# A change to a kernel

A Trainium2 kernel in raw Bass. Each change is traced through the code before it is run; then its result is given, and at the end why.

## The inputs

From the reference program:

~~~python
D_MODEL = 1024
BATCH = 1
SEQ = 256
DEPTH = 2
N_A_LAYERS = DEPTH // 2
N_B_LAYERS = DEPTH - N_A_LAYERS
CHUNK = 128
GMLP_WIDTH = 2 * D_MODEL
GMLP_GROUPS = 16
GMLP_GROUP_DIM = GMLP_WIDTH // GMLP_GROUPS
N_HEADS = 16
HEAD_DIM = D_MODEL // N_HEADS
Q_BLOCK = 128
FFN_HIDDEN = -(-8 * D_MODEL // (3 * 256)) * 256
EPS = 1e-6
CHUNK_2 = 64
HEAD_DIM_2 = 64
ROPE_THETA = 10000.0
D_FF = 2816
DSA_Q_BLOCK = 32
A_HEADS = D_MODEL // (4 * HEAD_DIM_2)
A_VDIM = 2 * HEAD_DIM_2
B_HEADS = D_MODEL // (2 * HEAD_DIM_2)
IDX_HEADS = 8
IDX_DIM = 32
TOPK_MAX = 256
C_HEADS = D_MODEL // HEAD_DIM_2
C_LEFT_CHUNKS = 8
MAX_REL = 256
REL_TABLE = MAX_REL + CHUNK_2
MIX_WIDTH = A_HEADS * A_VDIM + B_HEADS * HEAD_DIM_2
EVEN_SIZES = (2 * A_HEADS * HEAD_DIM_2, 2 * A_HEADS * HEAD_DIM_2, A_HEADS * A_VDIM,
              B_HEADS * HEAD_DIM_2, B_HEADS * HEAD_DIM_2, B_HEADS * HEAD_DIM_2,
              IDX_HEADS * IDX_DIM, IDX_DIM, IDX_HEADS)
EVEN_PROJ = sum(EVEN_SIZES)
def setup_inputs(seed=0):
    out = dict(first_inputs(seed))
    for name, value in second_inputs(seed + 1).items():
        if name != "x":
            out[name + "_2"] = value
    return out
def setup_inputs(seed=0):
    import zlib
    import numpy as np
    out = dict(_drawn_inputs(seed))
    spreads = {}
    factors = {'a_b_in': 5.176,
     'a_ln_g': 4.747,
     'a_ln_b': 52.954,
     'kv_ada_b': 2.995,
     'k_norm_g': 4.038,
     'b_q_norm_g': 3.518,
     'even_subln_2': 60.931,
     'odd_rel_bias_2': 5.204,
     'norm_g_2': 2.816}
    for name, (base, spread) in spreads.items():
        noise = np.random.default_rng([zlib.crc32(name.encode()), seed]).standard_normal(out[name].shape)
        drawn = base * np.exp(spread * noise) if base else spread * noise
        out[name] = __import__('jax').numpy.asarray(drawn.astype(out[name].dtype))
    for name, factor in factors.items():
        out[name] = (out[name] * factor).astype(out[name].dtype)
    return out
~~~

## The kernel

This version passes the check below. Parts that the changes do not touch are left out, as marked.

~~~python
from contextlib import ExitStack
import numpy as np
import concourse.bass as bass
from concourse import mybir
F32 = mybir.dt.float32
F32R = mybir.dt.float32r
ALU = mybir.AluOpType
ACT = mybir.ActivationFunctionType
AX_X = mybir.AxisListType.X
D = 1024
T = 256
F = 2816
EPS = 1e-6
BIG = 3e38
GONE = -3.3e38
LAMBDA_INIT = 0.8 - 0.6
MAXC = 2048
NRAW, NW = 5, 3
def cols(c0, n=512):
    return [("w", c0, c0 + n)]
def projections():
    out = []
    def add(name, src, lead, kt, groups):
        out.append((name, kt, [[(src, lead, g)] if isinstance(g, list) else g for g in groups]))
    def split(c0, n):
        return [cols(c0 + 512 * i) for i in range(n)]
    def ffn(tag, gate, up, down, lead):
        (gs, g0), (us, u0) = gate, up
        groups = []
        for i in range(5):
            groups += [((gs, lead, cols(g0 + 512 * i)),), ((us, lead, cols(u0 + 512 * i)),)]
        groups.append(((gs, lead, cols(g0 + 2560, 256)), (us, lead, cols(u0 + 2560, 256))))
        add("gu" + tag, None, None, 8, groups)
        add("dn" + tag, down, lead, 22, split(0, 2))
# ... lines 35 to 56 left out
    return out
def width(parts):
    return sum(p[1] if p[0] == "zero" else p[2] - p[1] for _, _, g in parts for p in g)
def k_pieces(kt):
    n = -(-kt // 4)
    base, more = divmod(kt, n)
    out, at = [], 0
    for i in range(n):
        k = base + (i < more)
        out.append((at, k))
        at += k
    return out
def stream():
    main = []
    for name, kt, groups in projections():
        for gi, parts in enumerate(groups):
            parts = list(parts)
            for k0, k in k_pieces(kt) if width(parts) > 128 else [(0, kt)]:
                main.append(("mm", parts, k0, k, width(parts), (name, gi)))
    ada = []
    for c in range(24):
        ada.append(("ada", [("ada_w", (0,), cols(256 * c, 256))], 0, 8, 256, c))
    for c in range(12):
        ada.append(("ada", [("ada_w", (1,), cols(256 * c, 256))], 0, 8, 256, 24 + c))
        if c < 8:
            ada.append(("ada", [("kv_ada_w", (), cols(256 * c, 256))], 0, 8, 256, 48 + c))
    for c in range(12, 24):
        ada.append(("ada", [("ada_w", (1,), cols(256 * c, 256))], 0, 8, 256, 24 + c))
    items = ada[:8]
    ada = ada[8:]
    for i, m in enumerate(main):
        items.append(m)
        if i % 3 and ada:
            items.append(ada.pop(0))
    assert not ada
    out, off = [], 0
    for kind, parts, k0, k, n, tag in items:
        out.append((kind, off, parts, k0, k, n, tag))
        off += 128 * k * n
    return out, off
COLS = [("c", 8), ("ada_b", 96), ("kv_ada_b", 16), ("pre_mix_g", 16), ("post_mix_g", 16),
        ("pre_ffn_g", 16), ("post_ffn_g", 16), ("kv_norm_g", 8), ("a_b_u", 16), ("a_ln_g", 16),
        ("a_ln_b", 16), ("norm_g", 96), ("subln", 1), ("q_norm", 1), ("k_norm", 1), ("b_f", 1), ("lam", 4)]
COL, NCOL = {}, 0
# ... lines 101 to 103 left out
CSTS = [("ident", 128), ("ones", 128), ("bd64", 128), ("rot64", 128), ("rot32", 128), ("cos64", 256),
        ("sin64", 256), ("cos32", 256), ("sin32", 256), ("causal", 256), ("chunk", 256), ("tri", 128)]
CST, NCST = {}, 0
# ... lines 107 to 111 left out
    def rot(d):
        m = np.zeros((128, 128), np.float32)
        for i in range(128):
            low = i % d < d // 2
            m[i + d // 2 if low else i - d // 2, i] = -1.0 if low else 1.0
        return m
    def rope(d):
        inv = np.float32(10000.0) ** (-np.arange(0, d, 2, dtype=np.float32) / np.float32(d))
        ang = np.arange(T, dtype=np.float32)[None, :] * inv.astype(np.float32)[:, None]
        rows = p % (d // 2)
        return np.cos(ang).astype(np.float32)[rows], np.sin(ang).astype(np.float32)[rows]
# ... lines 123 to 131 left out
class Engine:
    def __init__(self, name, sem):
        self.name, self.sem = name, sem
        self.n = 0
        self.queue = []
        self.waited = {}
    def wait(self, tokens):
# ... lines 139 to 150 left out
        for s, v in need.items():
            if v > self.waited.get(s, 0):
                self.waited[s] = v
                self.queue.append(("wait", s, v))
    def op(self, fn, after=(), sig=True):
        self.wait(list(after))
        if not sig:
            self.queue.append(("op", fn, None, 0))
            return None
        self.n += 1
        self.queue.append(("op", fn, self.sem, 1))
        return (self.sem, self.n)
    def dma(self, fn, slot, after=()):
        self.wait(list(after))
        slot.count += 16
        self.queue.append(("op", fn, slot.sem, 16))
        return (slot.sem, slot.count)
    def play(self, eng):
        for x in self.queue:
            if x[0] == "wait":
                eng.wait_ge(x[1], x[2])
            else:
                ins = x[1](eng)
                if x[2] is not None:
                    ins.then_inc(x[2], x[3])
class Slot:
    def __init__(self, ap, sem=None):
        self.ap, self.sem, self.count, self.free = ap, sem, 0, []
class Ring:
    def __init__(self, slots):
        self.slots, self.i = slots, 0
    def take(self):
        s = self.slots[self.i % len(self.slots)]
        self.i += 1
        return s
def build(nc, w_d, col_d, cst_d, x_d, row_d, bs_d, ws_d, rel_d, out_d):
    ctx = ExitStack()
    with ctx:
        def sem(name):
            return ctx.enter_context(nc.semaphore(name))
        base = nc.sbuf_base
        total = (nc.sbuf_usable_end - base) // 32 * 32 - 32
        ctx.enter_context(nc.sbuf_tensor("arena", [128, total // 4], F32))
        base = (base + 31) // 32 * 32
        at = [0]
        def place(name, shape, dt, off):
            return nc.alloc_sbuf_tensor_at(name, shape, dt, offset=base + off)
        def area(nbytes):
            off = at[0]
            at[0] += (nbytes + 31) // 32 * 32
            assert at[0] <= total, (at[0], total)
            return off
        def sb(name, shape, dt=F32):
            n = 4
            for s in shape[1:]:
                n *= s
            return place(name, shape, dt, area(n))
        raw = [Slot(sb(f"raw{i}", [128, MAXC]), sem(f"s_raw{i}")) for i in range(NRAW)]
        whr = [Slot(sb(f"wh{i}", [128, MAXC], F32R)) for i in range(NW)]
        wlr = [Slot(sb(f"wl{i}", [128, MAXC], F32R)) for i in range(NW)]
        x = sb("x", [128, 8, T])
        hh = Slot(sb("hh", [128, 8, T], F32R))
        hl = Slot(sb("hl", [128, 8, T], F32R))
        ta = Ring([Slot(sb(f"ta{i}", [128, 4, T])) for i in range(2)])
        tb = Ring([Slot(sb(f"tb{i}", [128, 4, T])) for i in range(2)])
        big = area(2 * 22 * T * 4)
        hidh = Slot(place("hidh", [128, 22, T], F32R, big))
        hidl = Slot(place("hidl", [128, 22, T], F32R, big + 22 * T * 4))
        side = area(16384)
        cst = sb("cst", [128, NCST])
        col = sb("col", [128, NCOL])
        mod = sb("mod", [128, 112])
        cact = sb("cact", [128, 8])
        der = sb("der", [128, 10, 8])
        eps = sb("eps", [128, 1])
        red = Ring([Slot(sb(f"red{i}", [128, T])) for i in range(2)])
        rsq = sb("rsq", [128, T])
        rs = Slot(sb("rs", [128, T]))
        small = sb("small", [128, 64])
        def C(name):
            o, w = CST[name]
            return cst[:, o:o + w]
        def colat(name, i=0):
            return col[:, COL[name] + i:COL[name] + i + 1]
        ident, ones = C("ident"), C("ones")
        pst = [ctx.enter_context(nc.psum_tensor(f"pp{i}", [128, 2, 512], F32)) for i in range(4)]
        banks = [Slot(pst[i // 2][:, i % 2, :]) for i in range(8)]
        class Pair:
            def __init__(self, i):
                self.t = pst[i]
                self.b = (banks[2 * i], banks[2 * i + 1])
                self.tiles = self.t[:, :, :].rearrange("p b (m t) -> p (b m) t", t=T)
                self.rows = self.t[:, :, :]
            def free(self):
                return [self.b[0].free, self.b[1].free]
            def release(self, tok):
                self.b[0].free = [tok]
                self.b[1].free = [tok]
        pairs = Ring([Pair(0), Pair(1), Pair(2)])
        misc = Ring([banks[6], banks[7]])
        sp = Engine("sp", sem("s_sp"))
        act = Engine("act", sem("s_act"))
        dve = Engine("dve", sem("s_dve"))
        pe = Engine("pe", sem("s_pe"))
        pool = Engine("pool", sem("s_pool"))
        load_slot = {}
        def load(name, dst, src, after=()):
            s = Slot(None, sem("s_ld_" + name))
            load_slot[name] = pool.dma(lambda e: e.dma_start(dst, src), s, after)
            return load_slot[name]
        t_col = load("col", col[:, :], col_d)
        t_cst = load("cst", cst[:, :], cst_d)
        t_x = load("x", x[:, :, :], x_d.rearrange("(k p) t -> p k t", p=128))
        v = place("v", [128, 2, 2048], F32, big)
        wsT = place("wsT", [128, 16, 128], F32, big + 16384)
        bsb = place("bsb", [128, 16, 128], F32, big + 24576)
        binr = place("binr", [128, 2048], F32, big + 32768)
        t_ws = load("ws", wsT[:, :, :], ws_d.rearrange("s (g t) -> s g t", g=16))
        t_bin = load("bin", binr[:, :], row_d.partition_broadcast(128))
        t_bs = load("bs", bsb[:, :, :].rearrange("p g t -> p (g t)"), bs_d.partition_broadcast(128))
        t_eps = pool.op(lambda e: e.memset(eps[:, :], EPS))
        items, _ = stream()
        state = {"dma": 0, "prep": 0, "use": 0}
        landed, ready, freed = {}, {}, set()
        def start_loads(upto):
            while state["dma"] < min(upto, len(items)):
                i = state["dma"]
                if i >= NRAW and i - NRAW not in freed:
                    return
                kind, off, parts, k0, kt, n, tag = items[i]
                s = raw[i % NRAW]
                src = w_d[off:off + 128 * kt * n].rearrange("(p f) -> p f", p=128)
                landed[i] = sp.dma(lambda e, d=s.ap[:, 0:kt * n], src=src: e.dma_start(d, src), s, s.free)
                state["dma"] += 1
        mm_index = {}
        count = 0
        for i, it in enumerate(items):
            if it[0] == "mm":
                mm_index[i] = count
                count += 1
        def prepare(upto):
            while state["prep"] < min(upto, len(items)):
                i = state["prep"]
                kind, off, parts, k0, kt, n, tag = items[i]
                if kind == "mm":
                    s = raw[i % NRAW]
                    j = mm_index[i]
                    h, l = whr[j % NW], wlr[j % NW]
                    w = kt * n
                    th = act.op(lambda e, o=h.ap[:, 0:w], a=s.ap[:, 0:w]: e.activation(o, a, ACT.Copy),
                                [landed[i], h.free])
                    tl = dve.op(lambda e, o=l.ap[:, 0:w], a=s.ap[:, 0:w], b=h.ap[:, 0:w]:
                                e.tensor_tensor(o, a, b, ALU.subtract), [landed[i], th, l.free])
                    s.free = [th, tl]
                    ready[i] = (th, tl)
                    freed.add(i)
                    start_loads(i + NRAW + 1)
                state["prep"] += 1
        start_loads(NRAW)
        def mm(out, lhsT, rhs, start, stop, after=(), sig=False, **kw):
            return pe.op(lambda e: e.matmul(out, lhsT, rhs, start=start, stop=stop, skip_group_check=True, **kw),
                         after, sig)
        def transpose(out, in_, idn, after=(), sig=False):
            return pe.op(lambda e: e.transpose(out, in_, idn), after, sig)
        def activation(out, in_, func, after=(), **kw):
            return act.op(lambda e: e.activation(out, in_, func, **kw), after)
        def tt(out, a, b, op, after=()):
            return dve.op(lambda e: e.tensor_tensor(out, a, b, op), after)
        def stt(out, a, s, b, op0, op1, after=()):
            return dve.op(lambda e: e.scalar_tensor_tensor(out=out, in0=a, scalar=s, in1=b, op0=op0, op1=op1), after)
        def ts(out, a, s1, s2, op0, op1=None, after=()):
            if op1 is None:
                return dve.op(lambda e: e.tensor_scalar(out, a, s1, s2, op0), after)
            return dve.op(lambda e: e.tensor_scalar(out, a, s1, s2, op0, op1), after)
        t_cact = activation(cact[:, :], col[:, 0:8], ACT.Silu, [t_col])
        mod_tok = {}
        def ada_piece(i):
            kind, off, parts, k0, kt, n, c = items[i]
            s = raw[i % NRAW]
            w = s.ap[:, 0:2048].rearrange("p (k n) -> p k n", k=8)
            b = misc.take()
            for m in range(2):
                for k in range(8):
                    t = mm(b.ap[:, m:m + 1], w[:, k, m * 128:(m + 1) * 128], cact[:, k:k + 1], k == 0, k == 7,
                           [landed[i], t_cact, b.free] if m == 0 and k == 0 else (), sig=(m == 1 and k == 7))
            s.free = [t]
            freed.add(i)
            start_loads(i + NRAW + 1)
            bias = col[:, COL["ada_b"] + 2 * c:COL["ada_b"] + 2 * c + 2]
            b.free = [tt(mod[:, 2 * c:2 * c + 2], b.ap[:, 0:2], bias, ALU.add, [t])]
            mod_tok[c // 4] = b.free[0]
        def next_piece():
            while items[state["use"]][0] == "ada":
                i = state["use"]
                ada_piece(i)
                state["use"] += 1
                state["prep"] = max(state["prep"], state["use"])
            i = state["use"]
            j, seen = i, 0
            while j < len(items) and seen < 3:
                seen += items[j][0] == "mm"
                j += 1
            prepare(j)
            state["use"] += 1
            return i
        def group(name, gi, xh, xl, xtok, mode, pair=None):
            pair = pair or pairs.take()
            done = 0
            ktot = None
            while True:
                i = next_piece()
                kind, off, parts, k0, kt, n, tag = items[i]
                assert tag == (name, gi), (tag, name, gi)
                j = mm_index[i]
                last = i + 1 >= len(items) or all(
                    items[q][6] != tag or items[q][0] != "mm" for q in range(i + 1, min(i + 4, len(items))))
                wh = whr[j % NW].ap[:, 0:kt * n].rearrange("p (k n) -> p k n", k=kt)
                wl = wlr[j % NW].ap[:, 0:kt * n].rearrange("p (k n) -> p k n", k=kt)
                th, tl = ready[i]
                nm = n // 128 if mode == "T" else 2
                first = k0 == 0
                for m in range(nm):
                    if mode == "T":
                        out = pair.tiles[:, m, :]
                        fresh = first and m % 2 == 0
                    else:
                        out = pair.rows[:, m, 0:n]
                        fresh = first
                    for k in range(kt):
                        for q, xx in enumerate((xh, xl)):
                            a = [th, xtok[k0 + k][q]]
                            if first and k == 0 and q == 0:
                                a.append(pair.free())
                            xa = xx[:, k0 + k, :]
                            if mode == "T":
                                lh, rh = wh[:, k, m * 128:(m + 1) * 128], xa
                            else:
                                lh, rh = xa[:, m * 128:(m + 1) * 128], wh[:, k, :]
                            t = mm(out, lh, rh, fresh and k == 0 and q == 0, False, a,
                                   sig=(m == nm - 1 and k == kt - 1 and q == 1))
                whr[j % NW].free = [t, tl]
                for m in range(nm):
                    out = pair.tiles[:, m, :] if mode == "T" else pair.rows[:, m, 0:n]
                    for k in range(kt):
                        xa = xh[:, k0 + k, :]
                        if mode == "T":
                            lh, rh = wl[:, k, m * 128:(m + 1) * 128], xa
                        else:
                            lh, rh = xa[:, m * 128:(m + 1) * 128], wl[:, k, :]
                        t = mm(out, lh, rh, False, last and k == kt - 1, [tl],
                               sig=(m == nm - 1 and k == kt - 1))
                wlr[j % NW].free = [t]
                if last:
                    return pair, t
        def split(dsth, dstl, src, after, waitfree=()):
            th = activation(dsth, src, ACT.Copy, [after, waitfree])
            tl = tt(dstl, src, dsth, ALU.subtract, [th, after])
            return th, tl
        def stats(parts, n_feat):
            b = misc.take()
            for i, (src, toks) in enumerate(parts):
                a, r = ta.take(), red.take()
                t = activation(a.ap[:, :, :], src, ACT.Square, [toks, a.free])
                t = dve.op(lambda e, o=r.ap[:, :], s=a.ap[:, :, :].rearrange("p k t -> p t k"):
                           e.tensor_reduce(o, s, AX_X, ALU.add), [t, r.free])
                a.free = [t]
                tm = mm(b.ap[:, 0:T], ones, r.ap[:, :], i == 0, i == len(parts) - 1,
                        [t, t_cst, b.free if i == 0 else None], sig=True)
                r.free = [tm]
            t = activation(rsq[:, :], b.ap[:, 0:T], ACT.Sqrt, [tm, t_eps, state.get("rsq")],
                           bias=eps[:, 0:1], scale=1.0 / n_feat)
            b.free = [t]
            t = dve.op(lambda e: e.reciprocal(rs.ap[:, :], rsq[:, :]), [t, rs.free])
            state["rsq"] = t
            return t
        def bc4(ap, n=4):
            return ap.unsqueeze(1).to_broadcast([128, n, ap.shape[-1]])
        x_tok = [t_x, t_x]
        def make_h(acols, bcols, t_rs, after):
            toks = []
            last = None
            for m in range(8):
                if m % 4 == 0:
                    s = tb.take()
                o = s.ap[:, m % 4, :]
                t = stt(o, x[:, m, :], acols[:, m:m + 1], rs.ap[:, :], ALU.mult, ALU.mult,
                        [x_tok[m // 4], t_rs, after, s.free if m % 4 == 0 else None])
                if bcols is None:
                    th = activation(hh.ap[:, m, :], o, ACT.Copy, [t, hh.free])
                    tl = tt(hl.ap[:, m, :], o, hh.ap[:, m, :], ALU.subtract, [th, hl.free])
                else:
                    th = activation(hh.ap[:, m, :], o, ACT.Identity, [t, hh.free, after], bias=bcols[:, m:m + 1])
                    tl = stt(hl.ap[:, m, :], o, bcols[:, m:m + 1], hh.ap[:, m, :], ALU.add, ALU.subtract,
                             [th, hl.free])
                toks.append((th, tl))
                if m % 4 == 3:
                    s.free = [tl]
            rs.free = [tl]
            return toks
        def residual(outs, scols, after):
            t_rs = stats([(p.tiles[:, :, :], [t]) for p, t in outs], D)
            for half, (p, t0) in enumerate(outs):
                s = tb.take()
                for m in range(4):
                    t = stt(s.ap[:, m, :], p.tiles[:, m, :], scols[:, 4 * half + m:4 * half + m + 1], rs.ap[:, :],
                            ALU.mult, ALU.mult, [t0, t_rs, after, s.free if m == 0 else None])
                p.release(t)
                xa = x[:, 4 * half:4 * half + 4, :]
                t = tt(xa, xa, s.ap[:, :, :], ALU.add, [t, x_tok])
                s.free = [t]
                x_tok[half] = t
            rs.free = [t]
        def x_stats():
            return stats([(x[:, 4 * i:4 * i + 4, :], [x_tok[i]]) for i in range(2)], D)
        def both(name, xh, xl, xtok, mode="T"):
            return [group(name, g, xh, xl, xtok, mode) for g in range(2)]
        def modcols(sec):
            return mod[:, 8 * sec:8 * sec + 8]
        def pcols(name, i):
            return col[:, COL[name] + 8 * i:COL[name] + 8 * i + 8]
        ndr = [0]
        def scaled(gains, sec, add_one):
            o = der[:, ndr[0] % 10, :]
            ndr[0] += 1
            t = stt(o, modcols(sec), 1.0 if add_one else 0.0, gains, ALU.add, ALU.mult, [mod_tok[sec], t_col])
            return o, t
        def swiglu(tag, toks):
            name = "gu" + tag
            ht = []
            hidh.free, hidl.free = [hidh.free], [hidl.free]
            for i in range(6):
                nt = 4 if i < 5 else 2
                if i < 5:
                    pg, tg = group(name, 2 * i, hh.ap, hl.ap, toks, "T")
                    g_ps = pg.tiles[:, :, :]
                else:
                    pg, tg = group(name, 10, hh.ap, hl.ap, toks, "T")
                    g_ps = pg.tiles[:, 0:2, :]
                a = ta.take()
                t = activation(a.ap[:, 0:nt, :], g_ps, ACT.Silu, [tg, a.free])
                if i < 5:
                    pg.release(t)
                    pu, tu = group(name, 2 * i + 1, hh.ap, hl.ap, toks, "T")
                    u_ps = pu.tiles[:, :, :]
                else:
                    pu, tu = pg, tg
                    u_ps = pg.tiles[:, 2:4, :]
                s = tb.take()
                t = tt(s.ap[:, 0:nt, :], a.ap[:, 0:nt, :], u_ps, ALU.mult, [t, tu, s.free])
                pu.release(t)
                a.free = [t]
                th, tl = split(hidh.ap[:, 4 * i:4 * i + nt, :], hidl.ap[:, 4 * i:4 * i + nt, :],
                               s.ap[:, 0:nt, :], t, [hidh.free, hidl.free])
                s.free = [th, tl]
                ht += [(th, tl)] * nt
            hh.free = hl.free = [tu]
            outs = both("dn" + tag, hidh.ap, hidl.ap, ht)
            hidh.free = hidl.free = [outs[1][1]]
            return outs
        t_tri = tt(wsT[:, :, :], wsT[:, :, :], bc4(C("tri"), 16), ALU.mult, [t_ws, t_cst])
        while items[state["use"]][0] == "ada":
            ada_piece(state["use"])
            state["use"] += 1
            state["prep"] = max(state["prep"], state["use"])
        t_rs = x_stats()
        a0, ta0 = scaled(pcols("pre_mix_g", 0), 1, True)
        htok = make_h(a0, modcols(0), t_rs, [ta0, mod_tok[0]])
        bst = small[:, 0:48].rearrange("p (a g s) -> p a g s", a=2, g=4)
        mv = small[:, 48:52].rearrange("p (a s) -> p a s", a=2)
        rstd = small[:, 52:54]
        v_tok = []
        for g in range(4):
            p, t = group("a_v", g, hh.ap, hl.ap, htok, "N")
            s = tb.take()
            bias = binr[:, 512 * g:512 * g + 512]
            t = tt(s.ap[:, :, :].rearrange("p (a b) t -> p a (b t)", a=2), p.rows, bc4(bias, 2), ALU.add,
                   [t, t_bin, s.free])
            p.release(t)
            vg = v[:, :, 512 * g:512 * g + 512]
            t = activation(vg, s.ap[:, :, :].rearrange("p (a b) t -> p a (b t)", a=2), ACT.Gelu_apprx_tanh, [t])
            s.free = [t]
            for a in range(2):
                t = dve.op(lambda e, o=bst[:, a, g, :], i=v[:, a, 512 * g:512 * g + 512]: e.bn_stats(o, i), [t])
        for a in range(2):
            t = dve.op(lambda e, o=mv[:, a, :], i=bst[:, a, :, :].rearrange("p g s -> p (g s)"): e.bn_aggr(o, i), [t])
        t = activation(rstd, mv[:, :, 1], ACT.Sqrt, [t, t_eps], bias=eps[:, 0:1])
        t = dve.op(lambda e: e.reciprocal(rstd, rstd), [t])
        for a in range(2):
            t_v = ts(v[:, a, :], v[:, a, :], mv[:, a, 0:1], rstd[:, a:a + 1], ALU.subtract, ALU.mult, [t])
# ... lines 540 to 549 left out
        def gelu_u(g):
            p, tg = group("a_u", g, hh.ap, hl.ap, htok, "T")
            a = ta.take()
            for m in range(4):
                t = activation(a.ap[:, m, :], p.tiles[:, m, :], ACT.Gelu_apprx_tanh, [tg, a.free, t_col],
                               bias=colat("a_b_u", 4 * g + m))
            p.release(t)
            return a, t, tg
# ... lines 558 to 574 left out
        hidh.free = [t_sp_pe, sp_tok[-1]]
        hidl.free = [t_sp_pe, sp_tok[-1]]
# ... lines 577 to 587 left out
        hh.free = hl.free = [tg]
        outs = both("a_out", hidh.ap, hidl.ap, ht)
        hidh.free = hidl.free = [outs[1][1]]
        def after_mix(layer):
            s1, t1 = scaled(pcols("post_mix_g", layer), 6 * layer + 2, False)
            residual(outs, s1, [t1])
            a1, t1 = scaled(pcols("pre_ffn_g", layer), 6 * layer + 4, True)
            return make_h(a1, modcols(6 * layer + 3), x_stats(), [t1, mod_tok[6 * layer + 3]])
        htok = after_mix(0)
        outs = swiglu("0", htok)
        s1, t1 = scaled(pcols("post_ffn_g", 0), 5, False)
        residual(outs, s1, [t1])
        t_rs = x_stats()
# ... lines 601 to 604 left out
        PT = Ring([Slot(place(f"PT{i}", [128, T], F32, side + 10240 + 1024 * i)) for i in range(4)])
# ... lines 606 to 621 left out
        t2 = activation(lf[1][:, :], lf[0][:, :], ACT.Abs, [t])
        t2 = activation(lf[1][:, :], lf[1][:, :], ACT.Exp, [t2], scale=-1.0)
        t2 = activation(lf[1][:, :], lf[1][:, :], ACT.Ln, [t2], bias=1.0)
# ... lines 625 to 627 left out
        t_d = ts(nD[:, :], dT[:, :], -1.0, None, ALU.mult, after=[t])
        def head_norm(p, t0, gcol, dst, scale):
            a = ta.take()
            t = activation(a.ap[:, :, :], p.tiles, ACT.Square, [t0, a.free])
# ... lines 632 to 667 left out
        def attention(units, sbanks, tbanks, finish):
# ... lines 669 to 672 left out
            o_bank = {}
            def scores(u):
                nk = u["nk"]
                u["s"] = []
                for terms in u["subs"]:
# ... lines 678 to 693 left out
                    u["s"].append((sbuf, k, t))
            def exps(u):
                nk = u["nk"]
                u["p"] = []
                for sbuf, k, t in u["s"]:
                    pb = Pb.take()
                    t = activation(pb.ap[:, 0:nk], sbuf.ap[:, 0:nk], ACT.Exp, [t, pb.free], scale=-1.0,
                                   bias=st[:, k, 0:1], accum_out=st[:, k, 1:2])
                    sbuf.free = [t]
                    u["p"].append((pb, k, t))
            def normalise(u):
                nk = u["nk"]
                rt = []
# ... lines 707 to 711 left out
                else:
# ... lines 713 to 718 left out
                    u["w"] = (p0, t)
            def turn(u):
                nk = u["nk"]
                pb, t = u["w"]
                b = T_r.take()
                for kb in range(nk // 128):
                    tt_ = transpose(b.ap[:, 128 * kb:128 * kb + 128], pb.ap[:, 128 * kb:128 * kb + 128], ident,
                                    [t, b.free], sig=(kb == nk // 128 - 1))
                pb.free = [tt_]
                pt = PT.take()
                t = activation(pt.ap[:, 0:nk], b.ap[:, 0:nk], ACT.Copy, [tt_, pt.free])
                b.free = [t]
                u["pt"] = (pt, t)
            def values(u):
                pt, t = u["pt"]
                if u["tile"] not in o_bank:
                    o_bank[u["tile"]] = O_r.take()
                b = o_bank[u["tile"]]
                out = b.ap[u["rows"], 128 * u["qb"]:128 * u["qb"] + 128]
                n = u["nk"] // 128
                for kb in range(n):
                    tv = mm(out, u["v"](kb), pt.ap[:, 128 * kb:128 * kb + 128], kb == 0, kb == n - 1,
                            [t, u["vtok"], b.free], sig=(kb == n - 1))
                pt.free = [tv]
                if u["last"]:
                    finish(u["tile"], b, tv)
            for i in range(len(live) + 3):
                for stage, lag in ((scores, 0), (exps, 0), (normalise, 1), (turn, 2), (values, 3)):
                    if 0 <= i - lag < len(live):
                        stage(live[i - lag])
        def plain_units(qq, kk, vt, mask, after, extra=None, heads=16):
            us = []
            for h in range(heads):
                for qb in range(2):
                    nk = 128 * (qb + 1)
                    r = slice(64 * (h % 2), 64 * (h % 2) + 64)
                    terms = [(0, nk, qq[r, h // 2, 128 * qb:128 * qb + 128], kk[r, h // 2, 0:nk])]
                    if extra:
                        terms += extra(h, qb, nk)
                    us.append(dict(subs=[terms], nk=nk, mask=mask(qb), after=after, rows=r, tile=h // 2, qb=qb,
                                   v=(lambda kb, h=h: vt[:, kb, 64 * h:64 * h + 64]), vtok=after,
                                   last=(h % 2 == 1 and qb == 1)))
            return us
        def cmask(name):
            m = C(name)
            return lambda qb: m[:, 128:256] if qb == 0 else m
        ho = [None] * 8
        def forget_terms(h, qb, nk):
            r = slice(64 * (h % 2), 64 * (h % 2) + 64)
            c = 64 * (h % 2) + h
            one = ident[r, c:c + 1]
            return [(0, nk, dT[r, 128 * qb:128 * qb + 128], one.to_broadcast([64, nk])),
                    (0, nk, one.to_broadcast([64, 128]), nD[r, 0:nk])]
        def finish_fox(tile, b, t):
            s = tb.take()
            t = tt(s.ap[:, 0, :], b.ap[:, 0:T], gT[:, tile, :], ALU.mult, [t, t_gate, s.free])
            b.free = [t]
            th, tl = split(hh.ap[:, tile, :], hl.ap[:, tile, :], s.ap[:, 0, :], t, [hh.free, hl.free])
            s.free = [th, tl]
            ho[tile] = (th, tl)
        attention(plain_units(qT, kT, vv, cmask("causal"), [qk_tok, t_vv, t_d], forget_terms),
                  banks[0:3], banks[3:6], finish_fox)
        hidh.free = hidl.free = [ho[7][0], ho[7][1], (pe.sem, pe.n)]
        outs = both("o", hh.ap, hl.ap, list(ho))
        hh.free = hl.free = [outs[1][1]]
        htok = after_mix(1)
        outs = swiglu("1", htok)
        s1, t1 = scaled(pcols("post_ffn_g", 1), 11, False)
        residual(outs, s1, [t1])
        half_g = sb("half_g", [128, 4, 8])
        hg = {}
        for n, i in enumerate((1, 5, 7, 11)):
            hg[i] = (half_g[:, n, :], ts(half_g[:, n, :], pcols("norm_g", i), 0.5, None, ALU.mult, after=[t_col]))
        def ffn2(tag, pre, post):
            htok = make_h(pcols("norm_g", pre), None, x_stats(), [])
            outs = swiglu(tag, htok)
            residual(outs, hg[post][0], [hg[post][1]])
        def mix_h(i):
            return make_h(pcols("norm_g", i), None, x_stats(), [])
        prod = small[0:64, 56:58]
        el = small[:, 58:60]
        nlam = small[:, 60:61]
        lp = col[0:64, COL["lam"]:COL["lam"] + 4].rearrange("p (a b) -> p a b", b=2)
        t = tt(prod, lp[:, :, 0], lp[:, :, 1], ALU.mult, [t_col])
        b = misc.take()
        t = mm(b.ap[:, 0:2], ones[0:64, :], prod, True, True, [t, b.free], sig=True)
        t = activation(el, b.ap[:, 0:2], ACT.Exp, [t])
        b.free = [t]
        t_lam = stt(nlam, el[:, 1:2], LAMBDA_INIT, el[:, 0:1], ALU.subtract, ALU.subtract, [t])
        sub8 = small[:, 61:62]
        t_sub = ts(sub8, colat("subln"), 1.0 - LAMBDA_INIT, None, ALU.mult, after=[t_col])
        ffn2("2", 0, 1)
        htok = mix_h(2)
        aq = place("aq", [128, 4, T], F32, big)
# ... lines 813 to 825 left out
        for s in rl.slots:
            s.free = [big_free]
        def rope(p, t0, nt, kind, dst, scale, keep=False):
            a = ta.take()
            t = activation(a.ap[:, :, :], p.tiles, ACT.Copy, [t0, a.free])
# ... lines 831 to 850 left out
        a.free = [a.free, t]
        t_iw = ts(iw[:, :, :], b.ap[:, 0:256].rearrange("p (n c) -> p n c", n=2)[:, :, 0:8], 0.0625, None, ALU.mult,
                  after=[t, big_free])
        b.free = [t_iw]
# ... lines 855 to 881 left out
        def top64(rounds):
            t = t_acc
            for _ in range(rounds):
                for qb in range(2):
                    nk = 128 * (qb + 1)
                    s8, o = top8[:, qb, :], sc[:, qb, 0:nk]
                    t = dve.op(lambda e, a=s8, b=o: e.max(a, b), [t])
                    t = dve.op(lambda e, a=s8, b=o: e.match_replace(b, a, b, GONE), [t])
            return t
# ... lines 891 to 905 left out
        hh.free = hl.free = [t]
# ... lines 907 to 917 left out
        def finish_a(tile, b, t):
            t = dve.op(lambda e, o=oa[:, tile, :], i=b.ap[:, 0:T]: e.tensor_copy(o, i), [t, big_free])
            b.free = [t]
            oa_tok.append(t)
# ... lines 922 to 928 left out
        a.free = [tm]
# ... lines 930 to 934 left out
        s.free = [t]
        th, tl = split(hh.ap[:, 0:4, :], hl.ap[:, 0:4, :], oa[:, :, :], t, [hh.free, hl.free])
        ho[0:4] = [(th, tl)] * 4
        def finish_at(first):
            def f(tile, b, t):
                th, tl = split(hh.ap[:, first + tile, :], hl.ap[:, first + tile, :], b.ap[:, 0:T], t,
                               [hh.free, hl.free])
                b.free = [th, tl]
                ho[first + tile] = (th, tl)
            return f
        attention(plain_units(bq, bk, bv, lambda qb: sel[:, qb, 0:128 * (qb + 1)], [t_bq, t_bk, t_bv, t_sel],
                              heads=8), banks[0:3], banks[3:6], finish_at(4))
        hidh.free = hidl.free = [ho[3][0], ho[3][1], ho[7][0], ho[7][1], (pe.sem, pe.n)]
        outs = both("even_out", hh.ap, hl.ap, list(ho))
        hh.free = hl.free = [outs[1][1]]
# ... lines 950 to 963 left out
        for g in range(2):
            p, t = group("odd", 2 + g, hh.ap, hl.ap, htok, "T")
            t_ok = dve.op(lambda e, o=ok[:, 4 * g:4 * g + 4, :], i=p.tiles: e.tensor_copy(o, i), [t, big_free])
            p.release(t_ok)
        for g in range(2):
            p, t = group("odd", 4 + g, hh.ap, hl.ap, htok, "N")
            hh.free = hl.free = [t]
            t_ov = activation(ov[:, :, 512 * g:512 * g + 512], p.rows, ACT.Copy, [t, big_free])
            p.release(t_ov)
        ho = [None] * 8
        def bias_terms(h, qb, nk):
            return [(128 * kb, 128 * kb + 128, bT[:, h, 128 * (qb - kb):128 * (qb - kb) + 128], ident)
                    for kb in range(qb + 1)]
        us = plain_units(oq, ok, ov, lambda qb: None, [t_oq, t_ok, t_ov, t_rel], bias_terms)
        attention(us, banks[0:3], banks[3:6], finish_at(0))
        hidh.free = hidl.free = [ho[7][0], ho[7][1], (pe.sem, pe.n)]
        outs = both("odd_out", hh.ap, hl.ap, list(ho))
        hh.free = hl.free = [outs[1][1]]
        residual(outs, pcols("norm_g", 9), [])
        ffn2("5", 10, 11)
        s_out = Slot(None, sem("s_out"))
        ov_d = out_d.rearrange("(k p) t -> p k t", p=128)
        for i in range(2):
            t = sp.dma(lambda e, i=i: e.dma_start(ov_d[:, 4 * i:4 * i + 4, :], x[:, 4 * i:4 * i + 4, :]), s_out,
                       [x_tok[i]])
        sp.wait([t])
        assert state["use"] == len(items)
        block = ctx.enter_context(nc.Block())
        @block.sync
        def _(e):
            sp.play(e)
        @block.gpsimd
        def _(e):
            pool.play(e)
        @block.scalar
        def _(e):
            act.play(e)
        @block.vector
        def _(e):
            dve.play(e)
        @block.tensor
        def _(e):
            pe.play(e)
# ... lines 1007 to 1009 left out
    for kind, off, parts, k0, kt, n, tag in items:
        blocks = []
        for src, lead, g in parts:
# ... lines 1013 to 1024 left out
def pack_columns(inputs):
    def c(a):
        return np.asarray(a).reshape(-1, 128).T
# ... lines 1028 to 1030 left out
    made = {
# ... lines 1032 to 1036 left out
        "subln": c(inputs["even_subln_2"]), "q_norm": c(np.tile(inputs["b_q_norm_g"][0], 2)),
        "k_norm": c(np.tile(inputs["k_norm_g"], 2)), "b_f": c(np.concatenate([f16, z, f16, z])),
# ... lines 1039 to 1041 left out
def lay_out_bias(rel):
    k, q = np.arange(128)[:, None], np.arange(T)[None, :]
    out = rel[:, np.maximum(q - k + 63, 0)].transpose(1, 0, 2)
    return np.ascontiguousarray(np.where((k // 64 <= q // 64)[:, None, :], out, np.float32(-BIG)))
def kernel(**inputs):
# ... lines 1047 to 1058 left out
    aps = {n: nc.dram_tensor("in_" + n, a.shape, F32, kind="ExternalInput").ap() for n, a in arrays.items()}
    out = nc.dram_tensor("out_T", (D, T), F32, kind="ExternalOutput").ap()
# ... lines 1061 to 1064 left out
~~~

## The check

Each version is built for the chip and then run in the instruction-level simulator with its race detector on. The run must end, and the outputs must be finite and agree with the reference within bounds. A version can fail by a data race, a semaphore race, a deadlock, NaN or inf, wrong values, a read of memory that it has not written, or a refusal by the build. The simulator fills memory that was never written with NaN and refuses most reads of bytes that still belong to an earlier tile. The race detector takes semaphore waits and drains, with what follows from them, as order. Queue order serves between TensorE's matmuls and transposes, except in the row-tile case below; on another engine it does not order a compute instruction's write after an earlier compute instruction's read, whatever the distance. It also counts as data races, when nothing orders them, two engines on one PSUM bank and 32-partition quadrant, reads included; two matmuls from different row tiles of one tiling mode into one bank and quadrant; and two Pool instructions in which different Q7 cores both read or both write the same 16 partitions, the cores being counted from each operand's start partition. A wait on an engine's compute instruction covers its earlier compute instructions. Most reads of SBUF or PSUM bytes last written under another tensor's name are refused, padding included.

## Change 1, to the kernel above

~~~diff
--- before.py
+++ after.py
@@ -223,7 +223,7 @@
         cact = sb("cact", [128, 8])
         der = sb("der", [128, 10, 8])
         eps = sb("eps", [128, 1])
-        red = Ring([Slot(sb(f"red{i}", [128, T])) for i in range(2)])
+        gv = Ring([Slot(sb(f"gv{i}", [128, 256])[:, :]) for i in range(2)])
         rsq = sb("rsq", [128, T])
         rs = Slot(sb("rs", [128, T]))
         small = sb("small", [128, 64])
@@ -265,9 +265,6 @@
         wsT = place("wsT", [128, 16, 128], F32, big + 16384)
         bsb = place("bsb", [128, 16, 128], F32, big + 24576)
         binr = place("binr", [128, 2048], F32, big + 32768)
-        t_ws = load("ws", wsT[:, :, :], ws_d.rearrange("s (g t) -> s g t", g=16))
-        t_bin = load("bin", binr[:, :], row_d.partition_broadcast(128))
-        t_bs = load("bs", bsb[:, :, :].rearrange("p g t -> p (g t)"), bs_d.partition_broadcast(128))
         t_eps = pool.op(lambda e: e.memset(eps[:, :], EPS))
         items, _ = stream()
         state = {"dma": 0, "prep": 0, "use": 0}
@@ -307,6 +304,10 @@
                     start_loads(i + NRAW + 1)
                 state["prep"] += 1
         start_loads(NRAW)
+        late = [landed[NRAW - 1]]
+        t_ws = load("ws", wsT[:, :, :], ws_d.rearrange("s (g t) -> s g t", g=16), late)
+        t_bin = load("bin", binr[:, :], row_d.partition_broadcast(128), late)
+        t_bs = load("bs", bsb[:, :, :].rearrange("p g t -> p (g t)"), bs_d.partition_broadcast(128), late)
         def mm(out, lhsT, rhs, start, stop, after=(), sig=False, **kw):
             return pe.op(lambda e: e.matmul(out, lhsT, rhs, start=start, stop=stop, skip_group_check=True, **kw),
                          after, sig)
@@ -329,11 +330,24 @@
             s = raw[i % NRAW]
             w = s.ap[:, 0:2048].rearrange("p (k n) -> p k n", k=8)
             b = misc.take()
-            for m in range(2):
+            if i < 8 and i % 2 == 0:
+                for m in range(2):
+                    for k in range(8):
+                        t = mm(b.ap[:, m:m + 1], w[:, k, m * 128:(m + 1) * 128], cact[:, k:k + 1], k == 0, k == 7,
+                               [landed[i], t_cact, b.free], sig=(m == 1 and k == 7))
+                s.free = [t]
+            else:
+                a = gv.take()
                 for k in range(8):
-                    t = mm(b.ap[:, m:m + 1], w[:, k, m * 128:(m + 1) * 128], cact[:, k:k + 1], k == 0, k == 7,
-                           [landed[i], t_cact, b.free] if m == 0 and k == 0 else (), sig=(m == 1 and k == 7))
-            s.free = [t]
+                    if k == 0:
+                        t = ts(a.ap, w[:, k, :], cact[:, 0:1], None, ALU.mult, after=[landed[i], t_cact, a.free])
+                    else:
+                        t = stt(a.ap, w[:, k, :], cact[:, k:k + 1], a.ap, ALU.mult, ALU.add, [t])
+                s.free = [t]
+                for m in range(2):
+                    t = mm(b.ap[:, m:m + 1], a.ap[:, m * 128:(m + 1) * 128], ones[:, 0:1], True, True,
+                           [t, t_cst, b.free] if m == 0 else (), sig=(m == 1))
+                a.free = [t]
             freed.add(i)
             start_loads(i + NRAW + 1)
             bias = col[:, COL["ada_b"] + 2 * c:COL["ada_b"] + 2 * c + 2]
@@ -369,60 +383,61 @@
                 th, tl = ready[i]
                 nm = n // 128 if mode == "T" else 2
                 first = k0 == 0
-                for m in range(nm):
+                def product(m, k, w, xx, after, stop=False, sig=False):
+                    wa, xa = w[:, k, :], xx[:, k0 + k, :]
                     if mode == "T":
-                        out = pair.tiles[:, m, :]
-                        fresh = first and m % 2 == 0
+                        out, lh, rh = pair.tiles[:, m, :], wa[:, m * 128:(m + 1) * 128], xa
                     else:
-                        out = pair.rows[:, m, 0:n]
-                        fresh = first
-                    for k in range(kt):
-                        for q, xx in enumerate((xh, xl)):
-                            a = [th, xtok[k0 + k][q]]
-                            if first and k == 0 and q == 0:
-                                a.append(pair.free())
-                            xa = xx[:, k0 + k, :]
-                            if mode == "T":
-                                lh, rh = wh[:, k, m * 128:(m + 1) * 128], xa
-                            else:
-                                lh, rh = xa[:, m * 128:(m + 1) * 128], wh[:, k, :]
-                            t = mm(out, lh, rh, fresh and k == 0 and q == 0, False, a,
-                                   sig=(m == nm - 1 and k == kt - 1 and q == 1))
+                        out, lh, rh = pair.rows[:, m, 0:n], xa[:, m * 128:(m + 1) * 128], wa
+                    fresh = first and k == 0 and w is wh and xx is xh and (mode == "N" or m % 2 == 0)
+                    return mm(out, lh, rh, fresh, stop, after, sig)
+                if last:
+                    toks = []
+                    for m in range(nm):
+                        for k in range(kt):
+                            xt = xtok[k0 + k]
+                            product(m, k, wh, xh, [th, xt[0], pair.free() if first and k == 0 else None])
+                            product(m, k, wh, xl, [xt[1]])
+                            t = product(m, k, wl, xh, [tl], k == kt - 1, k == kt - 1)
+                        toks.append(t)
+                    whr[j % NW].free = [t, tl]
+                    wlr[j % NW].free = [t]
+                    pair.toks = toks
+                    return pair, t
+                for k in range(kt):
+                    xt = xtok[k0 + k]
+                    for m in range(nm):
+                        product(m, k, wh, xh, [th, xt[0], pair.free() if first and k == 0 else None])
+                        t = product(m, k, wh, xl, [xt[1]], sig=(m == nm - 1 and k == kt - 1))
                 whr[j % NW].free = [t, tl]
-                for m in range(nm):
-                    out = pair.tiles[:, m, :] if mode == "T" else pair.rows[:, m, 0:n]
-                    for k in range(kt):
-                        xa = xh[:, k0 + k, :]
-                        if mode == "T":
-                            lh, rh = wl[:, k, m * 128:(m + 1) * 128], xa
-                        else:
-                            lh, rh = xa[:, m * 128:(m + 1) * 128], wl[:, k, :]
-                        t = mm(out, lh, rh, False, last and k == kt - 1, [tl],
-                               sig=(m == nm - 1 and k == kt - 1))
+                for k in range(kt):
+                    for m in range(nm):
+                        t = product(m, k, wl, xh, [tl], sig=(m == nm - 1 and k == kt - 1))
                 wlr[j % NW].free = [t]
-                if last:
-                    return pair, t
         def split(dsth, dstl, src, after, waitfree=()):
             th = activation(dsth, src, ACT.Copy, [after, waitfree])
             tl = tt(dstl, src, dsth, ALU.subtract, [th, after])
             return th, tl
-        def stats(parts, n_feat):
-            b = misc.take()
-            for i, (src, toks) in enumerate(parts):
-                a, r = ta.take(), red.take()
-                t = activation(a.ap[:, :, :], src, ACT.Square, [toks, a.free])
-                t = dve.op(lambda e, o=r.ap[:, :], s=a.ap[:, :, :].rearrange("p k t -> p t k"):
-                           e.tensor_reduce(o, s, AX_X, ALU.add), [t, r.free])
-                a.free = [t]
-                tm = mm(b.ap[:, 0:T], ones, r.ap[:, :], i == 0, i == len(parts) - 1,
-                        [t, t_cst, b.free if i == 0 else None], sig=True)
-                r.free = [tm]
-            t = activation(rsq[:, :], b.ap[:, 0:T], ACT.Sqrt, [tm, t_eps, state.get("rsq")],
-                           bias=eps[:, 0:1], scale=1.0 / n_feat)
-            b.free = [t]
-            t = dve.op(lambda e: e.reciprocal(rs.ap[:, :], rsq[:, :]), [t, rs.free])
-            state["rsq"] = t
-            return t
+        class Stats:
+            def __init__(self, n_tiles):
+                self.b, self.i, self.n = misc.take(), 0, n_tiles
+            def add(self, src, toks):
+                if self.i % 4 == 0:
+                    self.a = ta.take()
+                sq = self.a.ap[:, self.i % 4, :]
+                t = activation(sq, src, ACT.Square, [toks, self.a.free if self.i % 4 == 0 else None])
+                self.tm = mm(self.b.ap[:, 0:T], ones, sq, self.i == 0, self.i == self.n - 1,
+                             [t, t_cst, self.b.free if self.i == 0 else None], sig=True)
+                self.i += 1
+                if self.i % 4 == 0:
+                    self.a.free = [self.tm]
+            def done(self):
+                t = activation(rsq[:, :], self.b.ap[:, 0:T], ACT.Sqrt, [self.tm, t_eps, state.get("rsq")],
+                               bias=eps[:, 0:1], scale=1.0 / (128 * self.n))
+                self.b.free = [t]
+                t = dve.op(lambda e: e.reciprocal(rs.ap[:, :], rsq[:, :]), [t, rs.free])
+                state["rsq"] = t
+                return t
         def bc4(ap, n=4):
             return ap.unsqueeze(1).to_broadcast([128, n, ap.shape[-1]])
         x_tok = [t_x, t_x]
@@ -447,21 +462,37 @@
                     s.free = [tl]
             rs.free = [tl]
             return toks
-        def residual(outs, scols, after):
-            t_rs = stats([(p.tiles[:, :, :], [t]) for p, t in outs], D)
-            for half, (p, t0) in enumerate(outs):
+        def residual(outs, scols, after, more=True):
+            y = Stats(8)
+            for half, (p, _) in enumerate(outs):
+                for m in range(4):
+                    y.add(p.tiles[:, m, :], p.toks[m])
+            t_rs = y.done()
+            nx = Stats(8) if more else None
+            for half, (p, _) in enumerate(outs):
                 s = tb.take()
                 for m in range(4):
-                    t = stt(s.ap[:, m, :], p.tiles[:, m, :], scols[:, 4 * half + m:4 * half + m + 1], rs.ap[:, :],
-                            ALU.mult, ALU.mult, [t0, t_rs, after, s.free if m == 0 else None])
+                    k = 4 * half + m
+                    t = stt(s.ap[:, m, :], p.tiles[:, m, :], scols[:, k:k + 1], rs.ap[:, :],
+                            ALU.mult, ALU.mult, [p.toks[m], t_rs, after, s.free if m == 0 else None])
+                    if m % 2 == 1:
+                        xa = x[:, k - 1:k + 1, :]
+                        t2 = tt(xa, xa, s.ap[:, m - 1:m + 1, :], ALU.add, [t, x_tok])
+                        if more:
+                            nx.add(x[:, k - 1, :], [t2])
+                            nx.add(x[:, k, :], [t2])
                 p.release(t)
-                xa = x[:, 4 * half:4 * half + 4, :]
-                t = tt(xa, xa, s.ap[:, :, :], ALU.add, [t, x_tok])
-                s.free = [t]
-                x_tok[half] = t
+                s.free = [t2]
+                x_tok[half] = t2
             rs.free = [t]
+            state["x"] = nx.done() if more else None
         def x_stats():
-            return stats([(x[:, 4 * i:4 * i + 4, :], [x_tok[i]]) for i in range(2)], D)
+            if "x" not in state:
+                s = Stats(8)
+                for k in range(8):
+                    s.add(x[:, k, :], [x_tok[k // 4]])
+                state["x"] = s.done()
+            return state["x"]
         def both(name, xh, xl, xtok, mode="T"):
             return [group(name, g, xh, xl, xtok, mode) for g in range(2)]
         def modcols(sec):
@@ -507,7 +538,6 @@
             outs = both("dn" + tag, hidh.ap, hidl.ap, ht)
             hidh.free = hidl.free = [outs[1][1]]
             return outs
-        t_tri = tt(wsT[:, :, :], wsT[:, :, :], bc4(C("tri"), 16), ALU.mult, [t_ws, t_cst])
         while items[state["use"]][0] == "ada":
             ada_piece(state["use"])
             state["use"] += 1
@@ -515,6 +545,7 @@
         t_rs = x_stats()
         a0, ta0 = scaled(pcols("pre_mix_g", 0), 1, True)
         htok = make_h(a0, modcols(0), t_rs, [ta0, mod_tok[0]])
+        t_tri = tt(wsT[:, :, :], wsT[:, :, :], bc4(C("tri"), 16), ALU.mult, [t_ws, t_cst])
         bst = small[:, 0:48].rearrange("p (a g s) -> p a g s", a=2, g=4)
         mv = small[:, 48:52].rearrange("p (a s) -> p a s", a=2)
         rstd = small[:, 52:54]
@@ -742,8 +773,8 @@
                 pt.free = [tv]
                 if u["last"]:
                     finish(u["tile"], b, tv)
-            for i in range(len(live) + 3):
-                for stage, lag in ((scores, 0), (exps, 0), (normalise, 1), (turn, 2), (values, 3)):
+            for i in range(len(live) + 4):
+                for stage, lag in ((scores, 0), (exps, 1), (normalise, 2), (turn, 3), (values, 4)):
                     if 0 <= i - lag < len(live):
                         stage(live[i - lag])
         def plain_units(qq, kk, vt, mask, after, extra=None, heads=16):
@@ -789,10 +820,10 @@
         hg = {}
         for n, i in enumerate((1, 5, 7, 11)):
             hg[i] = (half_g[:, n, :], ts(half_g[:, n, :], pcols("norm_g", i), 0.5, None, ALU.mult, after=[t_col]))
-        def ffn2(tag, pre, post):
+        def ffn2(tag, pre, post, more=True):
             htok = make_h(pcols("norm_g", pre), None, x_stats(), [])
             outs = swiglu(tag, htok)
-            residual(outs, hg[post][0], [hg[post][1]])
+            residual(outs, hg[post][0], [hg[post][1]], more)
         def mix_h(i):
             return make_h(pcols("norm_g", i), None, x_stats(), [])
         prod = small[0:64, 56:58]
@@ -980,7 +1011,7 @@
         outs = both("odd_out", hh.ap, hl.ap, list(ho))
         hh.free = hl.free = [outs[1][1]]
         residual(outs, pcols("norm_g", 9), [])
-        ffn2("5", 10, 11)
+        ffn2("5", 10, 11, False)
         s_out = Slot(None, sem("s_out"))
         ov_d = out_d.rearrange("(k p) t -> p k t", p=128)
         for i in range(2):
~~~

### Trace

1. Hunks in order.
 - Ring `red` becomes `gv`: two [128,256] fp32 slots, the same 2 KiB.
 - The `ws`, `bin` and `bs` loads move behind `late`, the fifth raw load.
 - `ada_piece`: items 0, 2, 4, 6 stay matrix-vector on PE. The others fold eight k-slices on DVE into `gv`, then use two matmuls with `ones[:, 0:1]`.
 - `group`: the last piece runs m by m with one token per m in `pair.toks`. Earlier pieces run k by k.
 - `stats` becomes class `Stats`: per-tile Square into a `ta` quarter, eight accumulating matmuls in one misc bank.
 - `residual` uses `p.toks[m]` and computes the next x statistics inside. `x_stats` caches them in `state["x"]`.
 - `t_tri` moves after `make_h`.
 - Attention stage lags grow by one.
 - `ffn2` gets `more`; the last call passes False.

2. Late loads. `landed[4]` is raw4's semaphore at 16. It is issued by `start_loads(NRAW)` just above, with an empty `s.free`, so no cycle exists. Can a later DMA on raw4 meet this wait early? Its `s.free` token comes from a consumer that waited for `landed[4]`, so the first 16 are complete before any second batch. Readers: `t_tri` lists `t_ws`, and the a_v loop lists `t_bin`. `bsb`'s reader is left out.

3. `ada_piece`, item 1. `ts(a.ap, w[:, 0, :], cact[:, 0:1], ...)` writes gv0 first, and then seven `stt` each wait `[t]`. That matters because the Trainium skill warns that a Vector read right after a Vector write is not safe without a semaphore. Every operand starts at partition 0, in SBUF. The scalar is [128,1], which is legal. `s.free = [t]` is the last DVE read. The first matmul waits that DVE token, `t_cst` and `b.free`. lhsT is [128,128] and the moving operand [128,1], giving column m as the sum over partitions, which equals the old sum. Both use start=True. The second clears only bits, not data, over the whole bank, the first's column included, and nothing is added there later. Item 3 takes gv1; item 5 takes gv0 with `a.free` set by PE at item 1. This hunk closes.

4. `group`, start flags. `fresh` is true only for `wh` with `xh` at k == 0 of the first piece, on m even in mode T. Mode T, non-last first piece, k=0: m=0 clears bank 0, and m=1 then finds clear bits and overwrites; m=2 clears bank 1. In the k-outer order each m=0 start still comes before m=1's first write, and later k never start. If a group has one piece and is last, m=0 runs fully, then m=1 overwrites on clear bits. Sums agree up to rounding order.
 Weight slots: in a non-last piece `whr.free` has the final `xl` product and `tl`, and `wlr.free` the final `wl` product. In the last piece both use the final t. Products wait `th`, both x tokens and `tl`. Good.

5. `Stats` storage. `y` takes two `ta` slots (items 0–3 and 4–7), each released with the matmul that read its last quarter. Squares 1–3 follow the first one's wait on the ACT queue. `y` holds one misc bank, finishes in `done()`, and only then does `nx` take the other. No other `misc.take` intervenes. `1/(128*8)` equals 1/D.

6. `rs` and the cache. `y.done()` writes `rs` after `rs.free`. The eight `stt` read it, `rs.free = [t]` is set, and only then does `nx.done()` rewrite it. Each printed `x_stats()` after the first follows a `residual` with more=True. The final one passes False and has no reader of `state["x"]`. Also closed.

7. `residual`, the early reads. The line is `y.add(p.tiles[:, m, :], p.toks[m])`. The pair tensor is [128, 2, 512], and tiles are 256 columns, so tiles 0 and 1 lie in one 2 KiB bank and tiles 2 and 3 in the next. `toks[0]` is signalled on the last `wl` matmul of m=0. PE then begins m=1 in that same bank. Does anything keep ACT's Square of tile 0 back until m=1 is done?
 The Square's own waits are `toks[0]` and the `ta` slot's `free`.

8. Earlier waits on the ACT queue. For outs[0], ACT has already passed the `prepare` copies emitted during group 1. With NW = 3, the newest copy, two pieces beyond group 1's last piece i, waits `whr` of the piece before i. That piece belongs to group 1, so group 0 is complete before its Squares. For outs[1] the newest such wait covers only the piece before the last one. The last piece's four m-blocks are ordered for ACT by `toks[0..3]` alone.
 The `ta` slot for tiles 4–7 was freed by much older work, before these groups finished. The statistics matmuls sit behind the group on PE and do not hold ACT.

9. So on outs[1] of the first `after_mix(0)`, ACT is released by `toks[0]` and reads columns 0–255 of a bank on all four quadrants. Meanwhile PE has 3·kt matmuls still to write into columns 256–511 of that bank. Tile 2 against tile 3 repeats this in the next bank. The Trainium skill's PSUM page says disjoint columns of one bank and quadrant still collide, a TensorE write against a ScalarE read included. The old code waited for the group's final `t`. The new `stt` reads wait `t_rs`, which lies after everything, so only the Squares are exposed.

10. `nx.add` reads x after `t2`, which waits both `x_tok`. Tiles already updated are not written again in this pass. `s.free = [t2]` covers the `tb` readers. No fault here.

11. Attention lag. `scores(i)` now takes its bank before `exps(i-1)` is emitted. With one sub per unit, two `sbuf` slots are outstanding, since `exps` reads those and not the banks. Units with two subs could need four, but that call, the ring setup and the `st` ring are left out, so nothing rests on them. It would come later than step 9 in any case.

12. Weighing. No build refusal or cycle of waits showed up, and the arithmetic is preserved. The first fault met is the unordered ACT read beside PE's write in one PSUM bank, at the first `residual`. It is structural, since no wait covers it, and PE goes straight on to m=1, so the two accesses should truly overlap. The forecast is a data race.

Verdict before the run: it fails with a data race (chance of passing: 5 in 100).

### Result

The version failed with a data race.

~~~text
PsumBankConflict: PSUM bank conflict (core 0): Activation READ(pp1) and the earlier PE WRITE(pp1) both use PSUM bank 2, partitions 0-31, and nothing orders them: the earlier instruction is PE instruction #1082 and engine Activation is only synchronized with PE instructions through #1070.
Prior Instruction I-7872 :  PE Matmult out=[dt.float32@pp1_set+256:[[1024, 128], [1, 256]]] in=[dt.float32r@hidh_67_set+3840:[[5632, 128], [1, 256]], dt.float32r@wl2_59_set+1664:[[2048, 128], [1, 128]]] start_tensor_calc=False stop_tensor_calc=True tile_size=(128, 128) tile_position=(0, 0)  update:S[s_pe]++1
Current Instruction I-1181 : ACT Activation wait:S[s_pe]>=96 out=[dt.float32@ta1_64_set:[[1024, 128], [1, 256]]] in=[dt.float32@pp1_set:[[1024, 128], [1, 256]], 0, 1, 0] func=ActivationFunctionType.Square  update:S[s_act]++1
~~~

## Trying a fix

Steps 7 to 9 found this. PE #1070 is `toks[0]`; #1082, twelve matmuls later, writes pp1+256 and is `toks[1]`. ACT's Square of pp1 waits only for `S[s_pe]>=96`, though both tiles occupy bank 2. Each Square needs its bank's last writer.

~~~diff
--- before.py
+++ after.py
@@ -467,5 +467,5 @@
             for half, (p, _) in enumerate(outs):
                 for m in range(4):
-                    y.add(p.tiles[:, m, :], p.toks[m])
+                    y.add(p.tiles[:, m, :], p.toks[m | 1])
             t_rs = y.done()
             nx = Stats(8) if more else None
~~~

Tiles 0 and 1 now wait for `toks[1]`, tiles 2 and 3 for `toks[3]`, so PE has left the bank before ACT reads it. Bank-wise early statistics remain. The `stt` reads follow `t_rs`, and `p.release(t)` follows them. No storage or cycle is added. The longer attention lag is the main remaining risk: the call with two subs and the `st` ring are left out and could hide a reuse fault. The patch should pass otherwise. Chance of passing: 83 in 100.

The patched version passed the check.

The pass confirms that waiting for `toks[1]` and `toks[3]` orders every Square after PE's writes to its bank in the simulator; the patched version was not run on a chip. The patch cures the fault. It gives up the overlap of tile 0's Square with tile 1's matmuls, and of tile 2's with tile 3's, within a pair. The longer attention lags passed with the rest, but no run tested them alone.

## Why change 1 failed

The rule that decides the case is the checker's: two engines on one PSUM bank and 32-partition quadrant need an order, even at different columns. The passing kernel supplied it, because `stats` made each Square wait for the group's final `t`.

The Trainium skill's PSUM page supports the rule: a TensorE write against a ScalarE read collides at disjoint columns too, giving status 1004 and wrong read data. A chip would be harmed whenever the two overlap (not run).

The trace in hindsight. Steps 7 to 9 decided the case, and they hold: with kt = 4, the "3·kt matmuls" of step 9 are the distance that the message shows.

Step 8's choice of outs[1] is likely but not named by the message. It agrees with the code, since the copies already on ACT's queue order all of outs[0].

Step 11 left the units with two subs open, because that call and its rings are left out; the patched version keeps those lags. Its run also meets no objection to the GEMV, late-load and cached-statistics hunks in the simulator. Step 12's "should truly overlap" was a timing guess; the check needs only the missing order.

To carry over. When a wait on a whole matmul group is split into per-tile tokens, check which tiles share a 2 KiB PSUM bank and quadrant. An access by another engine needs an order against every TensorE write into that bank and quadrant, even when its own columns are finished. Either it waits for the last of those writes, as here, or the writes that come later wait for it.
